# A change to a kernel

A Trainium2 kernel in Tile. Each change is traced through the code before it is run; then its result is given, and at the end why.

## The inputs

From the reference program:

~~~python
D_MODEL = 2048
BATCH = 1
SEQ = 256
DEPTH = 1
N_META = 16
D_MIX = 2 * D_MODEL
D_CONV = D_MIX // 2
CONV_GROUPS = 16
SHORT_CONV_W = 3
D_SSM = D_MIX - D_CONV
SSM_HEAD_DIM = 64
SSM_HEADS = D_SSM // SSM_HEAD_DIM
SSM_GROUPS = 8
SSM_HEADS_PER_GROUP = SSM_HEADS // SSM_GROUPS
SSM_STATE = 128
SSM_CONV_W = 4
CHUNK = 128
SSD_FRONT_PAD = CHUNK - N_META
D_XBC = D_SSM + 2 * SSM_GROUPS * SSM_STATE
D_IN_PROJ = 3 * D_CONV + D_SSM + D_XBC + SSM_HEADS
D_FF = 4 * D_MODEL
EPS = 1e-6
DT_MIN = 1e-3
DT_MAX = 1e-1
kernel_name = "hymba_shortconv_ssd_hybrid_layer"
_first_inputs = setup_inputs
_narrow_inputs = setup_inputs
~~~

The reference program's inputs, by name, type and shape:

~~~text
x: float32 [1, 256, 2048]
meta_tokens: float32 [16, 2048]
w_in: float32 [1, 2048, 12320]
short_conv_w: float32 [1, 3, 2048]
conv_norm_g: float32 [1, 2048]
ssm_conv_w: float32 [1, 4, 4096]
ssm_conv_b: float32 [1, 4096]
dt_bias: float32 [1, 32]
a_log: float32 [1, 32]
d_skip: float32 [1, 32]
ssm_norm_g: float32 [1, 2048]
w_out: float32 [1, 4096, 2048]
pre_mix_g: float32 [1, 2048]
post_mix_g: float32 [1, 2048]
pre_mlp_g: float32 [1, 2048]
post_mlp_g: float32 [1, 2048]
w_ff1: float32 [1, 2048, 8192]
w_ff2: float32 [1, 8192, 2048]
~~~

## The kernel

This version passes the check below. Parts that the changes do not touch are left out, as marked.

~~~python
from contextlib import ExitStack, nullcontext
import numpy as np
import concourse.bass as bass
import concourse.tile as tile
from concourse import mybir
from concourse._compat import with_exitstack
F32 = mybir.dt.float32
F32R = mybir.dt.float32r
AF = mybir.ActivationFunctionType
ALU = mybir.AluOpType
AX = mybir.AxisListType
P = 128
D = 2048
SEQ = 256
META = 16
T = SEQ + META
KD = D // P
DFF = 4 * D
NFF = DFF // P
NCONV = 16
TAIL = 3
FL = {(1,0,2):(0,1),(1,1,0):(2,3)}
TCARGS = dict(schedule_with_timeline_sim=True)
NGRP = 8
EPS = 1e-6
O_B, O_C, O_V, O_Z, O_X = 0, 2048, 4096, 6144, 8192
O_SB, O_SC, O_DT = 10240, 11264, 12288
V_G0, V_GCN, V_GSN, V_SCW, V_CW, V_CB, V_DSK, V_DTB, V_AL, V_G2 = (
    0, 16, 32, 48, 96, 224, 256, 272, 273, 274)
NV = 290
C_ID, C_MASK, C_REP, C_SEL, C_M4, C_HOT, C_NS = (
    0, 128, 256, 384, 392, 396, 402)
NCST = 786
def bc(ap, axis, shape):
    return ap.unsqueeze(axis).broadcast_to(shape)
@with_exitstack
def hymba_layer(ctx: ExitStack, tc: tile.TileContext, ht, x, meta, vec, cst, g1, g3,
                w_in, w_out, w_ff1, w_ff2, out):
    nc = tc.nc
    PSUM = bass.MemoryType.PSUM
# ... lines 41 to 46 left out
    const = ctx.enter_context(tc.tile_pool(name="const", bufs=1))
    ring = ctx.enter_context(tc.tile_pool(name="ring", bufs=3))
    raws = ctx.enter_context(tc.tile_pool(name="raws", bufs=3, side="right"))
    yctx = ctx.enter_context(ExitStack())
    ybuf = yctx.enter_context(tc.tile_pool(name="ybuf", bufs=1, side="right"))
    nctx = ctx.enter_context(ExitStack())
    nrm = nctx.enter_context(tc.tile_pool(name="nrm", bufs=1, side="right"))
    pm = ctx.enter_context(tc.tile_pool(name="pm", bufs=4, space=PSUM))
    pa = ctx.enter_context(tc.tile_pool(name="pa", bufs=3, space=PSUM))
    pn = ctx.enter_context(tc.tile_pool(name="pn", bufs=1, space=PSUM))
    def banks(i):
        if i % 2 == 0:
            return [pm.tile([P, 512], F32, tag="mm", name="mm") for _ in range(4)]
        return ([pa.tile([P, 512], F32, tag="aux", name="mm") for _ in range(3)]
                + [pn.tile([P, 512], F32, tag="n", name="mm")])
    def auxbank():
        return pa.tile([P, 512], F32, tag="aux", name="aux")
    def rsqrt(r, v, t, u, meanwhile=None):
        act(t, v, AF.Sqrt)
        if meanwhile:
            meanwhile()
        else:
            ts(u, v, -0.5, None, op0=ALU.mult)
        nc.vector.reciprocal(r, t)
        mul(t, r, r)
        mul(t, t, u)
        stt(r, t, 1.5, r, op0=ALU.add, op1=ALU.mult)
    aux, clock = [], [0]
    def later(delay, fn):
        aux.append((clock[0] + delay, fn))
    def chain(steps):
        if steps:
            (delay, fn), rest = steps[0], steps[1:]
            def run():
                fn()
                chain(rest)
            later(delay, run)
    def pump():
        clock[0] += 1
        due = [a for a in aux if a[0] <= clock[0]]
        if due:
            first = min(due, key=lambda a: a[0])
            aux.remove(first)
            first[1]()
    def drain():
        while aux:
            pump()
    def kp(w, k0, nk, c0, n):
        return w[k0 * P:(k0 + nk) * P, c0:c0 + n].rearrange("(k p) n -> p k n", p=P)
# ... lines 96 to 99 left out
    pieces = []
# ... lines 101 to 110 left out
    base_out = len(pieces)
# ... lines 112 to 114 left out
    base_ff2 = len(pieces)
    pieces += [(2, [(0, 1024, kp(w_ff2, k, 2, 1024 * h, 1024))]) for h in range(2) for k in k_ff]
    parts = {}
    def fetch(i, which=("raw", "wh", "wl")):
        nk = pieces[i][0]
        got = []
        for t, d, n in (("raw", F32, 3), ("wh", F32R, 3), ("wl", F32R, 2)):
            if t not in which:
                continue
            if t == "raw":
                pool = raws
            elif i == base_ff1 - 1:
                pool, n = last, 1
            elif t == "wl" and i >= base_out + 2 and i % 3 == (1 if i < base_ff1 else 2):
                pool, n = wl3, 1
            else:
                pool = ring
            tile_ = pool.tile([P, 2048], d, tag=t, name=t, bufs=n)
            got.append(tile_.rearrange("p (k n) -> p k n", k=nk))
        return got
    def rows_in(i, raw, ks):
        for lo, hi, src in pieces[i][1]:
            nc.sync.dma_start(raw[:, ks, lo:hi], src[:, ks])
    def halve(raw, wh, wl, ks):
        nc.scalar.copy(wh[:, ks], raw[:, ks])
        nc.vector.tensor_sub(wl[:, ks], raw[:, ks], wh[:, ks])
    seven, sums = {}, {}
    def add_up(i):
        if i not in seven or i in sums:
            return
        raw = fetch(i, ("raw",))[0]
        rows_in(i, raw, slice(0, 2))
        t, th, tl = seven[i]()
        nc.vector.tensor_sub(t[:, 0:2], raw[:, :, 512:], raw[:, 0].rearrange("p (a n) -> p a n", a=2))
        nc.vector.tensor_sub(t[:, 2], raw[:, 1, 512:], t[:, 0])
        nc.vector.tensor_sub(t[:, 3], raw[:, 1, :512], t[:, 2])
        for half in (slice(0, 2), slice(2, 4)):
            nc.scalar.copy(th[:, half], t[:, half])
        nc.vector.tensor_sub(tl, t, th)
        sums[i] = (raw, th, tl)
    def load(i):
        if i >= len(pieces) or i in parts:
            return
        nk, ff1 = pieces[i][0], base_ff1 <= i < base_ff2
        if i in seven:
            add_up(i)
            raw, th, tl = sums[i]
            wh, wl = fetch(i, ("wh", "wl"))
            halve(raw, wh, wl, slice(1, 2))
            nc.scalar.copy(wh[:, 0, :512], raw[:, 0, :512])
            nc.vector.tensor_sub(wl[:, 0, :512], raw[:, 0, :512], wh[:, 0, :512])
            parts[i] = (wh, wl)
            return
        raw, wh, wl = fetch(i)
        rows_in(i, raw, slice(0, nk))
        for k in range(0, nk, 1 if ff1 else nk // 2):
            if ff1:
                g = vcol(V_G2 + (i - base_ff1) % 4 * 4 + k)
                act(wh[:, k], raw[:, k], AF.Copy, scale=g)
                stt(wl[:, k], raw[:, k], g, wh[:, k].bitcast(F32), op0=ALU.mult, op1=ALU.subtract)
            elif i < base_out + 2:
                halve(raw, wh, wl, slice(k, k + nk // 2))
            else:
                nc.scalar.copy(wh[:, k], raw[:, k])
        if not ff1 and i >= base_out + 2:
            nc.vector.tensor_sub(wl, raw, wh)
        parts[i] = (wh, wl)
    def piece(i):
        for d in range(3):
            load(i + d)
        return parts[i]
    vec_sb = const.tile([P, NV], F32, name="vec_sb")
    cst_sb = const.tile([P, NCST], F32, name="cst_sb")
    ident = cst_sb[:, C_ID:C_ID + P]
    ones = const.tile([P, P], F32, name="ones")
    nc.vector.memset(ones, 1.0)
    nsel = nrm.tile([P, 6, 64], F32R, name="nsel")
    hot = nrm.tile([P, 6, P], F32R, name="hot")
    rhl = nrm.tile([P, SEQ], F32R, name="rhl")
    def vcol(i):
        return vec_sb[:, i:i + 1]
    yt = [ybuf.tile([P, 2, SEQ], F32, tag=f"y{i}", name=f"y{i}") for i in range(16)]
    def scratch(tag, dtype=F32):
        t = nrm.tile([P, 2, SEQ], dtype, tag=tag, name=tag)
        return t.rearrange("p a b -> p (a b)")
    quarters = {}
    def sumsq(q, y2, rows):
        sq, sqh, sql = scratch("sq"), scratch("sqh", F32R), scratch("sql", F32R)
# ... lines 203 to 208 left out
        def products():
            if q not in quarters:
                quarters[q] = [pn.tile([P, 512], F32, tag="n", name="nps"), 0]
# ... lines 212 to 222 left out
    def norm_rows(q):
        ps = quarters[q][0]
        v = scratch("nv")[:64, :SEQ]
        rt = scratch("nr")[:64]
        r, t = rt[:, :SEQ], rt[:, SEQ:]
        ts(v, ps[:64, :SEQ], EPS, None, op0=ALU.add)
        rsqrt(r, v, t, v)
        nc.vector.tensor_copy(rhl[:64], r)
        nc.vector.tensor_sub(rhl[32:64], r[32:64], rhl[32:64])
    def norm_apply(q, i):
        rb = auxbank()
        if i < 2:
            y2, gcol, slots = yt[2 * q + i], V_GCN + 4 * q + 2 * i, (2 * i, 2 * i + 1)
        else:
            y2, gcol, slots = yt[8 + 2 * q + i - 2], V_GSN + 4 * q + 2 * (i - 2), (2 + i,)
        for n, slot in enumerate(slots):
            mm(rb[:, n * SEQ:(n + 1) * SEQ], lhsT=hot[:, slot], rhs=rhl, start=True, stop=True)
        for t in range(2):
            n = t if i < 2 else 0
            stt(y2[:, t], y2[:, t], vcol(gcol + t), rb[:, n * SEQ:(n + 1) * SEQ],
                op0=ALU.mult, op1=ALU.mult)
    with ExitStack() as p1:
        xxp = p1.enter_context(tc.tile_pool(name="xxp", bufs=1))
        xp = p1.enter_context(tc.tile_pool(name="xp", bufs=1, side="right"))
        sp = p1.enter_context(tc.tile_pool(name="sp", bufs=1))
        XX = [xxp.tile([P, 2, T], F32R, name=f"XX{k}") for k in range(KD)]
        XH, XL = ([x[:, i] for x in XX] for i in range(2))
        R0 = xp.tile([P, T], F32, name="R0")
        R0sq = xp.tile([P, T], F32, name="R0sq")
        dtt = xp.tile([P, 4, 32], F32, name="dtt")
        hlx = xp.tile([P, 2, P], F32, name="hlx")
        ah = xp.tile([P, 2, 4, P], F32R, name="ah")
        ecs = xp.tile([P, 2, 32], F32, name="ecs")
        carry = xp.tile([P, 32], F32, name="carry")
        xs0 = sp.tile([P, 2, T], F32, tag="xs", name="hs0", bufs=2)
        hs = [xs0[:, 0], xs0[:, 1]] + [yt[k].rearrange("p a b -> p (a b)")[:, :T] for k in range(2, KD)]
        wdt = sp.tile([P, 2, 256], F32, tag="xd", name="wdt").rearrange("p a b -> p (a b)")
        warm = xp.tile([P, 1], F32, name="warm")
        act(warm, ones[:, 0:1], AF.Square)
        nc.sync.dma_start(vec_sb[:, :V_GCN], vec[:, :V_GCN])
        rq = xp.tile([P, 3, 3], F32, name="rq")
        def split_input(k):
            if k % 4 == 0:
                first.append(fetch(k // 4))
                parts[k // 4] = first[-1][1:]
            one = slice(k % 4, k % 4 + 1)
            nc.sync.dma_start(hs[k], ht[k * P:(k + 1) * P, :])
            rows_in(k // 4, first[-1][0], one)
            halve(*first[-1], one)
            act(XH[k], hs[k], AF.Copy, scale=vcol(V_G0 + k))
            stt(XL[k], hs[k], vcol(V_G0 + k), XH[k].bitcast(F32), op0=ALU.mult, op1=ALU.subtract)
            if k == 8:
                nc.sync.dma_start(vec_sb[:, V_GCN:], vec[:, V_GCN:])
                nc.sync.dma_start(cst_sb, cst)
        first = []
        def norm_input(k):
            xg = sp.tile([P, T], F32, tag="acc", name="xg", bufs=3)
            stt(xg, hs[k], vcol(V_G0 + k), R0, op0=ALU.mult, op1=ALU.mult)
            nc.scalar.copy(XH[k], xg)
            nc.vector.tensor_sub(XL[k], xg, XH[k])
        def input_norms():
            v, r, t = rq[:, 0], rq[:, 1], rq[:, 2]
            nc.vector.memset(v, 0.0)
            for i, (src, n) in enumerate(((meta, META), (x[:P], P), (x[P:], P))):
                xn = raws.tile([P, 2048], F32, tag="raw", name="xn")[:n]
                nc.sync.dma_start(xn, src)
                act(xn, xn, AF.Square, accum_out=v[:n, i:i + 1])
            ts(v, v, 1.0 / D, EPS, op0=ALU.mult, op1=ALU.add)
            rsqrt(r, v, t, v)
            dg = sp.tile([P, T], F32, tag="th", name="dg", bufs=2)
            ps = auxbank()
            for i, (lo, n) in enumerate(((0, META), (META, P), (META + P, P))):
                ts(dg[:n, lo:lo + n], ident[:n, :n], r[:n, i:i + 1], None, op0=ALU.mult)
                mm(ps[:, lo:lo + n], lhsT=ones[:n], rhs=dg[:n, lo:lo + n], start=True, stop=True)
            nc.scalar.copy(R0, ps[:, :T])
            act(R0sq, R0, AF.Square)
        def small(tag, dtype=F32):
            if tag not in ("e", "d", "sts"):
                return scratch(tag, dtype)
            shape = [P, 2, 256] if tag == "sts" else [P, 4, P]
            t = sp.tile(shape, dtype, tag=tag, name="dt_" + tag, bufs=2 if tag == "d" else 1)
            return t.rearrange("p a b -> p (a b)")
        dts = {}
        def dt_proj():
# ... lines 307 to 321 left out
            dts["dv"] = dv
        def dt_softplus(step):
            if step == 0:
                dts.update(zip(("e", "s", "q", "p", "dt"),
# ... lines 326 to 343 left out
        def dt_decay():
# ... lines 345 to 349 left out
            an = sp.tile([32, 1], F32, tag="an", name="an")
# ... lines 351 to 359 left out
            dl = sp.tile([32, 32], F32, tag="dl", name="dl")
# ... lines 361 to 379 left out
        def dt_stack():
# ... lines 381 to 389 left out
            for c in range(2):
# ... lines 391 to 393 left out
                for lo, hi, src in ((0, 32, ahf), (32, 64, alo)):
                    mul(ah[lo:hi, c], bc(src[lo:hi, cs], 1, [32, 4, P]),
                                         bc(m4[lo:hi], 2, [32, 4, P]))
                for lo, hi in ((64, 96), (96, 128)):
                    nc.vector.tensor_copy(ah[lo:hi, c], bc(m4[lo:hi], 2, [32, 4, P]))
        def dt_consts():
            ts(vec_sb[:, V_CW:V_DSK], vec_sb[:, V_CW:V_DSK], 0.5, None, op0=ALU.mult)
            nc.vector.tensor_copy(nsel.rearrange("p i m -> p (i m)"), cst_sb[:, C_NS:C_NS + 384])
            for i in range(6):
                nc.vector.tensor_copy(hot[:, i], cst_sb[:, C_HOT + i:C_HOT + i + 1].broadcast_to([P, P]))
            nc.vector.memset(rhl.bitcast(F32), 0.0)
        pers = p1.enter_context(tc.tile_pool(name="pers", bufs=1))
        xem, bmt = [], []
        for i in range(2):
            a = pers.tile([P, 256], F32, name=f"xem{i}")
            b = pers.tile([P, P], F32, name=f"bmt{i}")
            nc.gpsimd.memset(a, 0.0)
            nc.gpsimd.memset(b, 0.0)
            xem.append(a)
            bmt.append(b)
        def conv4(ps, ft, width, off, dst):
            n = off + width
            raw = sp.tile([P, T], F32, tag="ev", name="ev", bufs=2)
            nc.scalar.copy(raw[:, :n], ps)
            acc = sp.tile([P, T], F32, tag="acc", name="acc", bufs=3)[:, :width]
            th = sp.tile([P, T], F32, tag="th", name="th", bufs=2)[:, :width]
# ... lines 420 to 428 left out
        def silu2(dst, z):
            th = sp.tile([P, T], F32, tag="th", name="th", bufs=2)
            act(th[:, :SEQ], z, AF.Tanh, scale=0.5)
            stt(dst, th[:, :SEQ], 1.0, z, op0=ALU.add, op1=ALU.mult)
        def first_gate(g, t):
            mul(sz[g][:, t], sz[g][:, t], R0[:, META:])
            silu2(sz[g][:, t], sz[g][:, t])
        def heads(ap):
            return ap.rearrange("p (h d) -> p h d", h=4)
        def ssd(g, xs, bf, cf):
            xe, bm = xem[g % 2], bmt[g % 2]
            sel = cst_sb[:, C_SEL + g:C_SEL + g + 1]
            xd = sp.tile([P, 2, 256], F32, tag="xd", name="xd")
            xe1 = sp.tile([P, 256], F32, tag="xe1", name="xe1")
            b1 = sp.tile([P, P], F32, tag="b1", name="b1")
            cb = sp.tile([P, 2, P], F32, tag="cb", name="cb")
            sts = sp.tile([P, 2, 256], F32, tag="sts", name="sts")
            yk = sp.tile([P, 2, 256], F32, tag="e", name="yk")
            ds = []
            got = {}
            def dts_of(i, n):
                return bc(dtt[:n, i, 4 * g:4 * g + 4], 2, [n, 4, 64])
            def flip_x():
                t1 = auxbank()
                for c in range(2):
                    for t in range(2):
                        tr(t1[:, (2 * c + t) * P:(2 * c + t + 1) * P],
                           xs[:, t, META + P * c:META + P * (c + 1)], ident)
                for c in range(2):
                    mul(heads(xd[:, c]), heads(t1[:, c * 256:(c + 1) * 256]), dts_of(c, P))
                mul(heads(xe1), heads(t1[:, 0:256]), dts_of(2, P))
            def flip_b():
                t2 = auxbank()
                for t in range(2):
                    tr(t2[:META, t * P:(t + 1) * P], xs[:, t, :META], ident)
                tr(t2[:META, 256:384], bf[:, :META], ident)
                tr(t2[:, 384:512], bf[:, META:META + P], ident)
                mul(heads(xe[:META]), heads(t2[:META, 0:256]), dts_of(3, META))
                nc.scalar.copy(bm[:META], t2[:META, 256:384])
                nc.scalar.copy(b1, t2[:, 384:512])
            def c_times_b():
                cbp = auxbank()
                for c in range(2):
                    mm(cbp[:, c * P:(c + 1) * P], lhsT=bf[:, META + P * c:META + P * (c + 1)],
                       rhs=cf[:, P * c:P * (c + 1)], start=True, stop=True)
                mul(cb, cbp[:, :256].rearrange("p (a b) -> p a b", a=2),
                    bc(cst_sb[:, C_MASK:C_MASK + P], 1, [P, 2, P]))
            def states():
                s_ = auxbank()
                mm(s_[:, 0:256], lhsT=bm, rhs=xe, start=True, stop=True)
                mm(s_[:, 256:512], lhsT=b1, rhs=xe1, start=True, stop=True)
                nc.scalar.copy(sts[:, 0], s_[:, 0:256])
                mul(heads(sts[:, 1]), heads(sts[:, 0]), bc(carry[:, 4 * g:4 * g + 4], 2, [P, 4, 64]))
                nc.vector.tensor_add(sts[:, 1], sts[:, 1], s_[:, 256:512])
            def within(c):
                def run():
                    lg = sp.tile([P, P], F32R, tag="lg", name="lg", bufs=2)
                    ts(lg, hlx[:, c], sel, None, op0=ALU.mult)
                    def products():
                        pd = auxbank()
                        mm(pd, lhsT=lg, rhs=ah[:, c].rearrange("p r l -> p (r l)"), start=True, stop=True)
                        d_ = sp.tile([P, 4, P], F32, tag="d", name="d_", bufs=2)
                        df = d_.rearrange("p r l -> p (r l)")
                        ts(df, pd, 0.0, None, op0=ALU.min)
                        act(df, df, AF.Exp)
                        ds.append(d_)
                        mul(d_, d_, bc(cb[:, c], 1, [P, 4, P]))
                    later(1, products)
                return run
            def from_start():
                po = auxbank()
                for c in range(2):
                    mm(po[:, 256 * c:256 * (c + 1)], lhsT=cf[:, P * c:P * (c + 1)], rhs=sts[:, c],
                       start=True, stop=True)
                for c in range(2):
                    mul(heads(yk[:, c]), heads(po[:, 256 * c:256 * (c + 1)]),
                        bc(ecs[:, c, 4 * g:4 * g + 4], 2, [P, 4, 64]))
            def outputs(c):
                if c == 0:
                    got["y"] = auxbank()
                for t in range(2):
                    for j in range(2):
                        r = 2 * t + j
                        mm(got["y"][64 * j:64 * (j + 1), t * 256 + c * P:t * 256 + (c + 1) * P],
                           lhsT=xd[:, c, r * 64:(r + 1) * 64], rhs=ds[c][:, r], start=True, stop=True)
            def flip_y():
                yo = auxbank()
                for c in range(2):
                    for t in range(2):
                        tr(yo[:, t * 256 + c * P:t * 256 + (c + 1) * P], yk[:, c, t * P:(t + 1) * P], ident)
                y2 = yt[8 + g]
                nc.vector.tensor_add(y2, y2, yo.rearrange("p (t l) -> p t l", t=2))
                stt(y2, sz.pop(g), 0.5, y2, op0=ALU.mult, op1=ALU.mult)
            def gate():
                y2 = yt[8 + g]
                for t in range(2):
                    stt(y2[:, t], xs[:, t, META:], vcol(V_DSK + 2 * g + t),
                        got["y"][:, t * SEQ:(t + 1) * SEQ], op0=ALU.mult, op1=ALU.add)
            def norm():
                sumsq(g // 2, yt[8 + g], (4 + g % 2,))
            chain([(5, flip_x), (1, flip_b), (1, c_times_b), (1, within(0)),
                   (1, states), (1, within(1)), (1, from_start), (1, lambda: outputs(0)), (1, lambda: outputs(1)),
                   (0, gate), (1, flip_y), (1, norm)])
        def product(o, wh, wl, k, f, kk, lo, both):
            fs = slice(f * P, (f + 1) * P)
            n, last = T - lo, kk == KD - 1
            if both:
                mm(o[:, :2 * n].rearrange("p (i t) -> p i t", i=2), lhsT=wh[:, k, fs], rhs=XX[kk][:, :, lo:],
                   start=(kk == 0), stop=False)
            else:
                mm(o[:, :n], lhsT=wh[:, k, fs], rhs=XH[kk][:, lo:], start=(kk == 0), stop=False)
                mm(o[:, :n], lhsT=wh[:, k, fs], rhs=XL[kk][:, lo:], start=False, stop=False)
            mm(o[:, :n], lhsT=wl[:, k, fs], rhs=XH[kk][:, lo:], start=False, stop=last)
        def whole(dst, ps):
            nc.scalar.copy(dst, ps[:, SEQ:])
            nc.vector.tensor_add(dst, dst, ps[:, :SEQ])
        t_lo = {"z": META, "b": META, "c": META - 2, "v": META - 2}
        for gi, (kind, idx) in enumerate(groups):
# ... lines 547 to 549 left out
            if kind == "s":
                xs = sp.tile([P, 2, T], F32, tag="xs", name="xs", bufs=2)
                bf = sp.tile([P, T], F32, tag="bf", name="bf", bufs=2)
                cf = sp.tile([P, SEQ], F32, tag="cf", name="cf", bufs=2)
            elif kind == "z":
                for g in (2 * idx, 2 * idx + 1):
                    sz[g] = sp.tile([P, 2, SEQ], F32, tag="sz", name="sz", bufs=2)
            elif kind == "c":
                cs_t = sp.tile([P, 4, SEQ + 2], F32, tag="cs", name="cs_t")
            for j in range(4):
# ... lines 560 to 562 left out
                if gi > 0 or j == 3:
                    for d in range(3):
                        load(4 * gi + j + d)
                if gi == 1 and j == 1:
                    input_norms()
                    nc.sync.dma_start(wdt.rearrange("p (k n) -> p k n", k=KD), kp(w_in, 0, KD, O_DT, 32))
                wh, wl = parts[4 * gi + j]
                if gi == 4:
                    for k in range(4 * j, 4 * j + 4):
                        norm_input(k)
                fmajor = gi > 0 or j == 3
                if not fmajor:
                    for k in range(4):
                        for f in range(4):
                            product(ps[f], wh, wl, k, f, 4 * j + k, META, False)
                for f in range(4):
# ... lines 579 to 606 left out
                    elif kind == "v":
                        ft = 4 * idx + f
                        q = sp.tile([P, T], F32, tag="ev", name="q", bufs=2)[:, :SEQ + 2]
# ... lines 610 to 614 left out
                    else:
                        yy = yt[2 * idx + f // 2][:, f % 2]
                        gate = o
                        if both:
                            gate = sp.tile([P, T], F32, tag="ev", name="gate", bufs=2)[:, :SEQ]
# ... lines 620 to 632 left out
    wl3 = ctx.enter_context(tc.tile_pool(name="wl3", bufs=1))
    h2p = ctx.enter_context(tc.tile_pool(name="h2p", bufs=1, reuse_waits="tile"))
    jit = ctx.enter_context(tc.tile_pool(name="jit", bufs=3))
    left = ctx.enter_context(tc.tile_pool(name="left", bufs=1))
    def tok_stationary(base, korder, src, parity, dst, gain, ssq, r, tail, done, between, late=None, sixth=None,
                       fast=((), ()), mixp=None, half_gain=None):
        npc = len(korder)
        split, mixed = {}, {}
        for h in range(2):
            for i in fast[h]:
                seven[base + npc * h + i] = room
        def prep(i):
            if i <= 2 * npc:
                load(base + i)
            if i >= 2 * npc or i in split:
                return
            yh = jit.tile([P, 2, SEQ], F32R, tag="jh", name="jh")
            yl = jit.tile([P, 2, SEQ], F32R, tag="jl", name="jl")
            s = src[korder[i % npc] // 2]
            nc.scalar.copy(yh, s)
            nc.vector.tensor_sub(yl, s, yh)
            split[i] = (yh, yl)
            if base + i in seven:
                a11, a21, a12, a22 = (s[:, k, P * b:P * (b + 1)] for k in range(2) for b in range(2))
                a = left.tile([P, 4, P], F32, tag="junk", name="js")
                ah_, al_ = mixes()
                nc.vector.tensor_add(a[:, 0], a21, a22)
                nc.vector.tensor_sub(a[:, 1], a[:, 0], a11)
                nc.vector.tensor_sub(a[:, 2], a11, a21)
                nc.vector.tensor_sub(a[:, 3], a12, a[:, 1])
                nc.scalar.copy(ah_, a)
                nc.vector.tensor_sub(al_, a, ah_)
                mixed[i] = (ah_, al_)
        def products(o, h, i, blk, nb):
            ns, bs = slice(512 * nb, 512 * (nb + 1)), slice(blk * P, (blk + 1) * P)
            wh, wl = parts[base + npc * h + i]
            yh, yl = split[npc * h + i]
            for k in range(2):
                first, last = i == 0 and k == 0, i == npc - 1 and k == 1
                mm(o, lhsT=yh[:, k, bs], rhs=wh[:, k, ns], start=first, stop=False)
                mm(o, lhsT=yh[:, k, bs], rhs=wl[:, k, ns], start=False, stop=False)
                mm(o, lhsT=yl[:, k, bs], rhs=wh[:, k, ns], start=False, stop=last)
        def mixes():
            got = mixp().rearrange("p (i k t) -> p i k t", i=2, k=4)
            return got[:, 0], got[:, 1]
        def seven_products(d, x, h, i, first, last):
            wh, wl = parts[base + npc * h + i]
            _, th, tl = sums[base + npc * h + i]
            yh, yl = split[npc * h + i]
            ah_, al_ = mixed[npc * h + i]
            def w(k, nb):
                return wh[:, k, 512 * nb:512 * (nb + 1)], wl[:, k, 512 * nb:512 * (nb + 1)]
            def y(k, blk):
                return yh[:, k, blk * P:(blk + 1) * P], yl[:, k, blk * P:(blk + 1) * P]
            def a(j):
                return ah_[:, j], al_[:, j]
            def t(j):
                return th[:, j], tl[:, j]
            for o, (lh, ll), (rh, rl) in ((x[0], y(0, 0), w(0, 0)), (d[0], y(1, 0), w(1, 0)), (x[1], a(0), t(0)),
                                          (x[3], a(2), t(1)), (d[1], a(3), w(1, 1)), (x[2], a(1), t(2)),
                                          (d[2], y(1, 1), t(3))):
                own = any(o is b for b in x)
                mm(o, lhsT=lh, rhs=rh, start=first and own, stop=False)
                mm(o, lhsT=lh, rhs=rl, start=False, stop=False)
                mm(o, lhsT=ll, rhs=rh, start=False, stop=last and own)
                pump()
        def part(h, blk, nb):
            return dst[blk][:, 512 * (2 * h + nb):512 * (2 * h + nb + 1)]
        def spread_shared(x, h):
            add = nc.vector.tensor_add
            e11, e12, e21, e22 = (part(h, blk, nb) for blk in range(2) for nb in range(2))
            nc.scalar.copy(e11, x[0])
            nc.scalar.copy(e22, x[1])
            add(e12, e11, x[2])
            add(e21, e12, x[3])
            add(e12, e12, e22)
            add(e22, e21, e22)
        def shared_late(four):
            _, hi, lo = room()
            for j, blk in ((0, 0), (1, 1)):
                nc.scalar.copy(hi[:, j], part(1, blk, 1))
                nc.vector.tensor_sub(lo[:, j], part(1, blk, 1), hi[:, j])
                later(3 + j, lambda j=j, blk=blk: [mm(four[2 * blk + 1], lhsT=idr, rhs=e[:, j], start=False, stop=False)
                                                  for e in (hi, lo)])
        def leave(o, h, blk, nb):
            i = 2 * h + nb
            ns = slice(512 * i, 512 * (i + 1))
# ... lines 720 to 732 left out
                def last_gain():
                    mul(dst[blk][:, ns], o, gain[i])
                rstd(r[:, blk:blk + 1], blk, (lambda: late.append(last_gain)) if late == [blk] else last_gain)
        for h in range(2):
# ... lines 737 to 741 left out
            for i in range(n):
                if sixth and h == 0 and i == 6:
                    gain = sixth()
                for d in range(3):
                    prep(npc * h + i + d)
                add_up(base + npc * h + i + 3)
                if i in fast[h]:
                    if i == fast[h][0]:
                        shared = banks(parity + h + 1)
                    seven_products(four, shared, h, i, i == fast[h][0], i == fast[h][-1])
                    continue
                for blk in range(2):
# ... lines 754 to 774 left out
    def square_sum(ap, total):
        junk = left.tile([P, 512], F32, tag="junk", name="junk")
        act(junk, ap, AF.Square, accum_out=total)
    def mean_square(v, sums):
        nc.vector.reduce_sum(v, sums, axis=AX.X)
        ts(v, v, 1.0 / D, EPS, op0=ALU.mult, op1=ALU.add)
    def rstd(dst, blk, meanwhile=None):
        rsqrt(dst, *(rv[:, blk, i:i + 1] for i in range(3)), meanwhile)
    def room(n=3):
        return [h2p.tile([P, 2048], d, tag=f"h2{c}", name=n_).rearrange("p (k n) -> p k n", k=4)
                for c, (n_, d) in enumerate((("t", F32), ("th", F32R), ("tl", F32R))[:n])]
    def mixp():
        return h2p.tile([P, 1024], F32R, tag="h23", name="mix")
    idr = left.tile([P, P], F32R, name="idr")
    nc.vector.tensor_copy(idr, ident)
    hres = left.tile([P, 2, D], F32, name="hres")
    ssq = left.tile([P, 3, 2, 4], F32, name="ssq")
    rr = left.tile([P, 3, 2], F32, name="rr")
    rv = left.tile([P, 2, 3], F32, name="rv")
    rg = left.tile([P, 1024], F32, tag="rg", name="rg")
    R2, dg2 = rg[:, :SEQ], rg[:, SEQ:2 * SEQ].rearrange("p (b t) -> p b t", b=2)
    xpool = ExitStack()
    last = xpool.enter_context(tc.tile_pool(name="last", bufs=1))
    xr = xpool.enter_context(tc.tile_pool(name="xr", bufs=1))
    xt = [xr.tile([P, D], F32, name=f"xt{blk}") for blk in range(2)]
    for blk in range(2):
        nc.scalar.dma_start(xt[blk], x[blk * P:(blk + 1) * P, :])
    def first_gain():
        drain()
        nctx.close()
        gains = xpool.enter_context(tc.tile_pool(name="gains", bufs=1))
        g1t = gains.tile([P, D], F32, name="g1t")
        nc.scalar.dma_start(g1t, g1.partition_broadcast(P).rearrange("p a b -> p (a b)"))
        return [g1t[:, 512 * i:512 * (i + 1)] for i in range(4)]
    flips, H2 = {}, {}
    def residual(blk, cs=range(4)):
        r = rr[:, 0, blk:blk + 1]
        for c in cs:
            step = P if (blk, c) == (1, 0) else 512
            for lo in range(512 * c, 512 * (c + 1), step):
                ns = slice(lo, lo + step)
                end = stt(hres[:, blk, ns], hres[:, blk, ns], r, xt[blk][:, ns], op0=ALU.mult, op1=ALU.add)
        return end
    def flip(blk, c):
        tp = flips[blk][c].rearrange("p (k t) -> p k t", k=4)
        bs = slice(blk * P, (blk + 1) * P)
        hi, lo = (H2[c][:, :, i, bs] for i in range(2))
        for k in range(4):
            flips["last"] = tr(tp[:, k], hres[:, blk, (4 * c + k) * P:(4 * c + k + 1) * P], ident)
        step = 1 if (blk, c) == (1, 0) else 4
        for k in range(0, 4, step):
            ks = slice(k, k + step)
            end_act = nc.scalar.copy(hi[:, ks], tp[:, ks])
            end_dve = nc.vector.tensor_sub(lo[:, ks], tp[:, ks], hi[:, ks])
        return end_act, end_dve
    def open_h2():
        yctx.close()
        for c in range(4):
            H2[c] = h2p.tile([P, 4, 2, SEQ], F32R, tag=f"h2{c}", name=f"h2{c}")
        flips[0] = banks(0)
    def between(blk, nb, i):
        for c in FL.get((blk, nb, i), ()):
            if not flips:
                open_h2()
            flip(0, c)
        return flips.pop("last", None)
    late = [1]
    tok_stationary(base_out, k_out, yt, 0, [hres[:, 0], hres[:, 1]], None, ssq[:, 0], rr[:, 0], TAIL,
                   lambda blk: blk or residual(blk), between, late, first_gain, ((7, 10), (2, 6, 10)), mixp)
# ... lines 844 to 846 left out
    def first_products(blk, j):
        bs = slice(blk * P, (blk + 1) * P)
        wh, wl = parts[base_ff1 + j]
        for k in range(4):
            hi, lo = (H2[j][:, k, i, bs] for i in range(2))
            mm(start[blk], lhsT=hi, rhs=wh[:, k], start=(j + k == 0), stop=False)
            mm(start[blk], lhsT=hi, rhs=wl[:, k], start=False, stop=False)
            mm(start[blk], lhsT=lo, rhs=wh[:, k], start=False, stop=(j + k == 6))
# ... lines 855 to 866 left out
    hbp = ctx.enter_context(tc.tile_pool(name="hbp", bufs=1, reuse_waits="tile"))
    hb = [hbp.tile([P, 2, SEQ], F32, tag=f"h{i}", name=f"h{i}") for i in range(NFF // 2)]
    def second_norm():
        for blk in range(2):
# ... lines 871 to 875 left out
        def spread():
            r2p = auxbank()
            for blk in range(2):
                mm(r2p[:, blk * P:(blk + 1) * P], lhsT=ones, rhs=dg2[:, blk], start=True, stop=True)
            nc.scalar.copy(R2, r2p[:, :SEQ])
        later(3, spread)
    tctx = ctx.enter_context(ExitStack())
    tpool = tctx.enter_context(tc.tile_pool(name="tpool", bufs=2))
    def second(ft, o):
        t_ = tpool.tile([P, SEQ], F32, tag="t", name="t_")
        if ft < 4:
            stt(t_, o, 0.0, R2, op0=ALU.max, op1=ALU.mult)
        else:
            nc.scalar.copy(t_, o[:, SEQ:])
            nc.vector.tensor_add(t_, t_, o[:, :SEQ])
            stt(t_, t_, 0.0, R2, op0=ALU.max, op1=ALU.mult)
        act(hb[ft // 2][:, ft % 2], t_, AF.Square)
# ... lines 893 to 904 left out
    def first_flip(blk):
        flat = left.tile([P, 512], F32, tag="junk", name="flat")
        nc.scalar.copy(flat, start[blk])
        def run():
            for f in range(4):
                tr(start[2 + f // 2][:, f % 2 * SEQ + blk * P:f % 2 * SEQ + (blk + 1) * P],
                   flat[:, f * P:(f + 1) * P], ident)
            if blk == 1:
                later(1, lambda: [second(f, start[2 + f // 2][:, f % 2 * SEQ:(f % 2 + 1) * SEQ]) for f in range(4)])
            else:
                first_flip(1)
        later(2, run)
    first_flip(0)
    for n in range(1, 16):
        ps = banks(n)
        for j in range(4):
            wh, wl = piece(base_ff1 + 4 * n + j)
            for f in range(4):
                fs = slice(f * P, (f + 1) * P)
                o = ps[f]
                for k in range(4):
# ... lines 926 to 933 left out
    fgp = ctx.enter_context(tc.tile_pool(name="fgp", bufs=1, side="right"))
    fg = [fgp.tile([P, D], F32, name=f"fg{blk}") for blk in range(2)]
    half = left.tile([P, 1024], F32, tag="rg", name="g3h")
    def g3_half(h):
        nc.scalar.dma_start(half, g3[:, 1024 * h:1024 * (h + 1)].partition_broadcast(P).rearrange("p a b -> p (a b)"))
        return [half[:, 512 * (i % 2):512 * (i % 2 + 1)] for i in range(4)]
    def result(blk):
        r = rr[:, 2, blk:blk + 1]
        for nb in range(4):
            ns = slice(512 * nb, 512 * (nb + 1))
            stt(fg[blk][:, ns], fg[blk][:, ns], r, hres[:, blk, ns], op0=ALU.mult, op1=ALU.add)
            nc.sync.dma_start(out[blk * P:(blk + 1) * P, ns], fg[blk][:, ns])
    tok_stationary(base_ff2, k_ff, hb, 0, fg, None, ssq[:, 2], rr[:, 2], 3, result, lambda *a: None,
                   fast=(range(4, 29, 4), range(2, 27, 4)), mixp=mixp, half_gain=g3_half)
def _constants():
    c = np.zeros((P, NCST), np.float32)
    p = np.arange(P)
    c[p, C_ID + p] = 1.0
    c[:, C_MASK:C_MASK + P] = np.where(p[None, :] >= p[:, None], 1.0, 0.0)
    c[p % 32, C_REP + p] = 1.0
    for g in range(NGRP):
        c[:, C_SEL + g] = (p % 32) // 4 == g
    for r in range(4):
        c[:, C_M4 + r] = (p % 32) % 4 == r
    for i in range(6):
        c[:, C_HOT + i] = (p % 32 == i) & (p < 64)
        for m in (i, 32 + i):
            c[:, C_NS + 64 * i + m] = 1.0 / 128 if i < 4 else 1.0 / 256
    return c
def kernel(**inputs):
# ... lines 964 to 966 left out
    def cols(v):
        return np.asarray(v).reshape(-1, P).T
    vec = np.concatenate([
# ... lines 970 to 975 left out
        np.tile(a["dt_bias"][0], 4)[:, None], np.tile(a["a_log"][0], 4)[:, None],
# ... lines 977 to 991 left out
    nc = bacc.Bacc("TRN2", target_bir_lowering=False, num_devices=1, dynamic_dma_scratch_size=256)
    args = [nc.dram_tensor(n, v.shape, F32, kind="ExternalInput").ap() for n, v in arrays.items()]
    args.append(nc.dram_tensor("out", (SEQ, D), F32, kind="ExternalOutput").ap())
# ... lines 995 to 999 left out
~~~

## The check

Each version is built for the chip and then run in the instruction-level simulator with its race detector on. The run must end, and the outputs must be finite and agree with the reference within bounds. A version can fail by a data race, a semaphore race, a deadlock, NaN or inf, wrong values, a read of memory that it has not written, or a refusal by the build. The simulator fills memory that was never written with NaN and refuses most reads of bytes that still belong to an earlier tile. Tile gives a tile its slot at its first write; tiles of one tag take their slots in the order in which the code first writes them, while other ready work may be reordered; a deadlock over slots is found when the kernel is built.

## Change 1, to the kernel above

~~~diff
--- before.py
+++ after.py
@@ -47,6 +47,7 @@
     const = ctx.enter_context(tc.tile_pool(name="const", bufs=1))
     ring = ctx.enter_context(tc.tile_pool(name="ring", bufs=3))
     raws = ctx.enter_context(tc.tile_pool(name="raws", bufs=3, side="right"))
+    dram = ctx.enter_context(tc.tile_pool(name="dram", bufs=1, space=bass.MemoryType.DRAM))
     yctx = ctx.enter_context(ExitStack())
     ybuf = yctx.enter_context(tc.tile_pool(name="ybuf", bufs=1, side="right"))
     nctx = ctx.enter_context(ExitStack())
@@ -138,31 +139,46 @@
     def halve(raw, wh, wl, ks):
         nc.scalar.copy(wh[:, ks], raw[:, ks])
         nc.vector.tensor_sub(wl[:, ks], raw[:, ks], wh[:, ks])
-    seven, sums = {}, {}
-    def add_up(i):
-        if i not in seven or i in sums:
+    OUT7 = [(7, 9, 11, 13), (2, 4, 6, 8, 10)]
+    FF7 = [range(2, 29, 2), range(2, 27, 2)]
+    order7 = [base + 32 // (2 if base == base_out else 1) * h + i
+              for base, sets in ((base_out, OUT7), (base_ff2, FF7)) for h in range(2) for i in sets[h]]
+    seven, begun, pres, todo = set(order7), {}, [], list(order7)
+    def ahead(step):
+        if step == 0:
+            if not todo:
+                return
+            i = todo.pop(0)
+            begun[i] = pres[-1].tile([P, 2048], F32, tag="pre", name="pre")
+            (_, _, src), = pieces[i][1]
+            nc.gpsimd.dma_start(begun[i].rearrange("p (k n) -> p k n", k=2), src)
+            begun["last"] = i
             return
-        raw = fetch(i, ("raw",))[0]
-        rows_in(i, raw, slice(0, 2))
-        t, th, tl = seven[i]()
-        nc.vector.tensor_sub(t[:, 0:2], raw[:, :, 512:], raw[:, 0].rearrange("p (a n) -> p a n", a=2))
-        nc.vector.tensor_sub(t[:, 2], raw[:, 1, 512:], t[:, 0])
-        nc.vector.tensor_sub(t[:, 3], raw[:, 1, :512], t[:, 2])
-        for half in (slice(0, 2), slice(2, 4)):
-            nc.scalar.copy(th[:, half], t[:, half])
-        nc.vector.tensor_sub(tl, t, th)
-        sums[i] = (raw, th, tl)
+        i = begun.get("last")
+        if i is None:
+            return
+        w11, w12, w21, w22 = (begun[i][:, 512 * j:512 * (j + 1)] for j in range(4))
+        if step == 1:
+            nc.vector.tensor_sub(w11, w12, w11)
+            nc.vector.tensor_sub(w12, w22, w12)
+        else:
+            nc.vector.tensor_sub(w22, w22, w11)
+            nc.vector.tensor_sub(w21, w21, w22)
+            kept = dram.tile([P, 2048], F32, name=f"u{i}")
+            nc.gpsimd.dma_start(kept, begun[i])
+            begun[i], begun["last"] = kept, None
     def load(i):
         if i >= len(pieces) or i in parts:
             return
         nk, ff1 = pieces[i][0], base_ff1 <= i < base_ff2
         if i in seven:
-            add_up(i)
-            raw, th, tl = sums[i]
-            wh, wl = fetch(i, ("wh", "wl"))
-            halve(raw, wh, wl, slice(1, 2))
-            nc.scalar.copy(wh[:, 0, :512], raw[:, 0, :512])
-            nc.vector.tensor_sub(wl[:, 0, :512], raw[:, 0, :512], wh[:, 0, :512])
+            tiles = [t.rearrange("p k n -> p (k n)")[:, :1536] for t in fetch(i)]
+            raw, wh, wl = tiles
+            (_, _, src), = pieces[i][1]
+            nc.sync.dma_start(raw[:, :512], src[:, 0, :512])
+            nc.sync.dma_start(raw[:, 512:], src[:, 1])
+            nc.scalar.copy(wh, raw)
+            nc.vector.tensor_sub(wl, raw, wh)
             parts[i] = (wh, wl)
             return
         raw, wh, wl = fetch(i)
@@ -184,7 +200,7 @@
             load(i + d)
         return parts[i]
     vec_sb = const.tile([P, NV], F32, name="vec_sb")
-    cst_sb = const.tile([P, NCST], F32, name="cst_sb")
+    cst_sb = const.tile([P, C_NS], F32, name="cst_sb")
     ident = cst_sb[:, C_ID:C_ID + P]
     ones = const.tile([P, P], F32, name="ones")
     nc.vector.memset(ones, 1.0)
@@ -261,6 +277,7 @@
         act(warm, ones[:, 0:1], AF.Square)
         nc.sync.dma_start(vec_sb[:, :V_GCN], vec[:, :V_GCN])
         rq = xp.tile([P, 3, 3], F32, name="rq")
+        ns_sb = scratch("sq")[:, :NCST - C_NS]
         def split_input(k):
             if k % 4 == 0:
                 first.append(fetch(k // 4))
@@ -273,7 +290,8 @@
             stt(XL[k], hs[k], vcol(V_G0 + k), XH[k].bitcast(F32), op0=ALU.mult, op1=ALU.subtract)
             if k == 8:
                 nc.sync.dma_start(vec_sb[:, V_GCN:], vec[:, V_GCN:])
-                nc.sync.dma_start(cst_sb, cst)
+                nc.sync.dma_start(cst_sb, cst[:, :C_NS])
+                nc.sync.dma_start(ns_sb, cst[:, C_NS:])
         first = []
         def norm_input(k):
             xg = sp.tile([P, T], F32, tag="acc", name="xg", bufs=3)
@@ -398,11 +416,12 @@
                     nc.vector.tensor_copy(ah[lo:hi, c], bc(m4[lo:hi], 2, [32, 4, P]))
         def dt_consts():
             ts(vec_sb[:, V_CW:V_DSK], vec_sb[:, V_CW:V_DSK], 0.5, None, op0=ALU.mult)
-            nc.vector.tensor_copy(nsel.rearrange("p i m -> p (i m)"), cst_sb[:, C_NS:C_NS + 384])
+            nc.vector.tensor_copy(nsel.rearrange("p i m -> p (i m)"), ns_sb)
             for i in range(6):
                 nc.vector.tensor_copy(hot[:, i], cst_sb[:, C_HOT + i:C_HOT + i + 1].broadcast_to([P, P]))
             nc.vector.memset(rhl.bitcast(F32), 0.0)
         pers = p1.enter_context(tc.tile_pool(name="pers", bufs=1))
+        pres.append(p1.enter_context(tc.tile_pool(name="pre1", bufs=2, side="right")))
         xem, bmt = [], []
         for i in range(2):
             a = pers.tile([P, 256], F32, name=f"xem{i}")
@@ -567,6 +586,10 @@
                     input_norms()
                     nc.sync.dma_start(wdt.rearrange("p (k n) -> p k n", k=KD), kp(w_in, 0, KD, O_DT, 32))
                 wh, wl = parts[4 * gi + j]
+                if gi >= 8:
+                    n = 4 * (gi - 8) + j
+                    if n < 63:
+                        ahead(n % 3)
                 if gi == 4:
                     for k in range(4 * j, 4 * j + 4):
                         norm_input(k)
@@ -635,12 +658,20 @@
     jit = ctx.enter_context(tc.tile_pool(name="jit", bufs=3))
     left = ctx.enter_context(tc.tile_pool(name="left", bufs=1))
     def tok_stationary(base, korder, src, parity, dst, gain, ssq, r, tail, done, between, late=None, sixth=None,
-                       fast=((), ()), mixp=None, half_gain=None):
+                       fast=((), ()), half_gain=None):
         npc = len(korder)
         split, mixed = {}, {}
-        for h in range(2):
-            for i in fast[h]:
-                seven[base + npc * h + i] = room
+        line = [npc * h + i for h in range(2) for i in fast[h]]
+        ut, th, tl, mixes = room()
+        def sums_in(n):
+            if n < len(line):
+                nc.sync.dma_start(ut, begun[base + line[n]])
+        def sums_split(n):
+            if n < len(line):
+                for half in (slice(0, 1024), slice(1024, 2048)):
+                    nc.scalar.copy(th[:, half], ut[:, half])
+                    nc.vector.tensor_sub(tl[:, half], ut[:, half], th[:, half])
+                sums_in(n + 1)
         def prep(i):
             if i <= 2 * npc:
                 load(base + i)
@@ -655,7 +686,7 @@
             if base + i in seven:
                 a11, a21, a12, a22 = (s[:, k, P * b:P * (b + 1)] for k in range(2) for b in range(2))
                 a = left.tile([P, 4, P], F32, tag="junk", name="js")
-                ah_, al_ = mixes()
+                ah_, al_ = (mixes[:, line.index(i) % 2, j] for j in range(2))
                 nc.vector.tensor_add(a[:, 0], a21, a22)
                 nc.vector.tensor_sub(a[:, 1], a[:, 0], a11)
                 nc.vector.tensor_sub(a[:, 2], a11, a21)
@@ -672,29 +703,27 @@
                 mm(o, lhsT=yh[:, k, bs], rhs=wh[:, k, ns], start=first, stop=False)
                 mm(o, lhsT=yh[:, k, bs], rhs=wl[:, k, ns], start=False, stop=False)
                 mm(o, lhsT=yl[:, k, bs], rhs=wh[:, k, ns], start=False, stop=last)
-        def mixes():
-            got = mixp().rearrange("p (i k t) -> p i k t", i=2, k=4)
-            return got[:, 0], got[:, 1]
         def seven_products(d, x, h, i, first, last):
             wh, wl = parts[base + npc * h + i]
-            _, th, tl = sums[base + npc * h + i]
             yh, yl = split[npc * h + i]
             ah_, al_ = mixed[npc * h + i]
-            def w(k, nb):
-                return wh[:, k, 512 * nb:512 * (nb + 1)], wl[:, k, 512 * nb:512 * (nb + 1)]
+            def w(j):
+                return wh[:, 512 * j:512 * (j + 1)], wl[:, 512 * j:512 * (j + 1)]
             def y(k, blk):
                 return yh[:, k, blk * P:(blk + 1) * P], yl[:, k, blk * P:(blk + 1) * P]
             def a(j):
                 return ah_[:, j], al_[:, j]
             def t(j):
-                return th[:, j], tl[:, j]
-            for o, (lh, ll), (rh, rl) in ((x[0], y(0, 0), w(0, 0)), (d[0], y(1, 0), w(1, 0)), (x[1], a(0), t(0)),
-                                          (x[3], a(2), t(1)), (d[1], a(3), w(1, 1)), (x[2], a(1), t(2)),
-                                          (d[2], y(1, 1), t(3))):
+                return th[:, 512 * j:512 * (j + 1)], tl[:, 512 * j:512 * (j + 1)]
+            for j, (o, (lh, ll), (rh, rl)) in enumerate((
+                    (x[1], a(0), t(0)), (x[3], a(2), t(1)), (d[2], y(1, 1), t(2)), (x[2], a(1), t(3)),
+                    (d[1], a(3), w(2)), (x[0], y(0, 0), w(0)), (d[0], y(1, 0), w(1)))):
                 own = any(o is b for b in x)
                 mm(o, lhsT=lh, rhs=rh, start=first and own, stop=False)
                 mm(o, lhsT=lh, rhs=rl, start=False, stop=False)
                 mm(o, lhsT=ll, rhs=rh, start=False, stop=last and own)
+                if j == 3:
+                    sums_split(line.index(npc * h + i) + 1)
                 pump()
         def part(h, blk, nb):
             return dst[blk][:, 512 * (2 * h + nb):512 * (2 * h + nb + 1)]
@@ -708,7 +737,7 @@
             add(e12, e12, e22)
             add(e22, e21, e22)
         def shared_late(four):
-            _, hi, lo = room()
+            hi, lo = (e.rearrange("p (j n) -> p j n", j=4) for e in (th, tl))
             for j, blk in ((0, 0), (1, 1)):
                 nc.scalar.copy(hi[:, j], part(1, blk, 1))
                 nc.vector.tensor_sub(lo[:, j], part(1, blk, 1), hi[:, j])
@@ -744,7 +773,9 @@
                     gain = sixth()
                 for d in range(3):
                     prep(npc * h + i + d)
-                add_up(base + npc * h + i + 3)
+                if npc * h + i == max(0, line[0] - 3):
+                    sums_in(0)
+                    sums_split(0)
                 if i in fast[h]:
                     if i == fast[h][0]:
                         shared = banks(parity + h + 1)
@@ -780,11 +811,10 @@
         ts(v, v, 1.0 / D, EPS, op0=ALU.mult, op1=ALU.add)
     def rstd(dst, blk, meanwhile=None):
         rsqrt(dst, *(rv[:, blk, i:i + 1] for i in range(3)), meanwhile)
-    def room(n=3):
-        return [h2p.tile([P, 2048], d, tag=f"h2{c}", name=n_).rearrange("p (k n) -> p k n", k=4)
-                for c, (n_, d) in enumerate((("t", F32), ("th", F32R), ("tl", F32R))[:n])]
-    def mixp():
-        return h2p.tile([P, 1024], F32R, tag="h23", name="mix")
+    def room():
+        ut, th, tl, mix = (h2p.tile([P, 2048], d, tag=f"h2{c}", name=n)
+                           for c, (n, d) in enumerate((("ut", F32), ("th", F32R), ("tl", F32R), ("mix", F32R))))
+        return ut, th, tl, mix.rearrange("p (s i k t) -> p s i k t", s=2, i=2, k=4)
     idr = left.tile([P, P], F32R, name="idr")
     nc.vector.tensor_copy(idr, ident)
     hres = left.tile([P, 2, D], F32, name="hres")
@@ -840,7 +870,7 @@
         return flips.pop("last", None)
     late = [1]
     tok_stationary(base_out, k_out, yt, 0, [hres[:, 0], hres[:, 1]], None, ssq[:, 0], rr[:, 0], TAIL,
-                   lambda blk: blk or residual(blk), between, late, first_gain, ((7, 10), (2, 6, 10)), mixp)
+                   lambda blk: blk or residual(blk), between, late, first_gain, OUT7)
     drain()
     flips[1] = banks(1)
     start = banks(0)
@@ -881,6 +911,7 @@
         later(3, spread)
     tctx = ctx.enter_context(ExitStack())
     tpool = tctx.enter_context(tc.tile_pool(name="tpool", bufs=2))
+    pres.append(tctx.enter_context(tc.tile_pool(name="pre2", bufs=1, side="right")))
     def second(ft, o):
         t_ = tpool.tile([P, SEQ], F32, tag="t", name="t_")
         if ft < 4:
@@ -919,6 +950,8 @@
         ps = banks(n)
         for j in range(4):
             wh, wl = piece(base_ff1 + 4 * n + j)
+            if j != 1:
+                ahead((0, 0, 1, 2)[j])
             for f in range(4):
                 fs = slice(f * P, (f + 1) * P)
                 o = ps[f]
@@ -944,7 +977,7 @@
             stt(fg[blk][:, ns], fg[blk][:, ns], r, hres[:, blk, ns], op0=ALU.mult, op1=ALU.add)
             nc.sync.dma_start(out[blk * P:(blk + 1) * P, ns], fg[blk][:, ns])
     tok_stationary(base_ff2, k_ff, hb, 0, fg, None, ssq[:, 2], rr[:, 2], 3, result, lambda *a: None,
-                   fast=(range(4, 29, 4), range(2, 27, 4)), mixp=mixp, half_gain=g3_half)
+                   fast=FF7, half_gain=g3_half)
 def _constants():
     c = np.zeros((P, NCST), np.float32)
     p = np.arange(P)
@@ -989,7 +1022,7 @@
         "w_ff1": np.ascontiguousarray(a["w_ff1"][0]),
         "w_ff2": np.ascontiguousarray(a["w_ff2"][0]),
     }
-    nc = bacc.Bacc("TRN2", target_bir_lowering=False, num_devices=1, dynamic_dma_scratch_size=256)
+    nc = bacc.Bacc("TRN2", target_bir_lowering=False, num_devices=1, dynamic_dma_scratch_size=1024)
     args = [nc.dram_tensor(n, v.shape, F32, kind="ExternalInput").ap() for n, v in arrays.items()]
     args.append(nc.dram_tensor("out", (SEQ, D), F32, kind="ExternalOutput").ap())
     with tile.TileContext(nc, **TCARGS) as tc:
~~~

### Trace

1. Hunks in order.
 - A DRAM pool `dram` is added, bufs=1.
 - `add_up` goes. `ahead(step)` builds weight sums in `pre` tiles by gpsimd DMA and stores them to DRAM tiles `u{i}`. `seven` is now fixed from the start.
 - `load` of a `seven` piece fetches 1536 columns.
 - `cst_sb` shrinks to 402 columns; the 384 NS columns go to `ns_sb`, nrm tag "sq".
 - Pools `pre1` (2 x 8192 B) and `pre2` (8192 B), both side right.
 - `ahead` calls are added in the phase 1 loop and the ff1 loop.
 - `tok_stationary` calls `room()` once for ut/th/tl/mix (tags h20..h23); `sums_in`/`sums_split` refill ut, th and tl; the mix tile has two slots.
 - `seven_products` is reordered; `shared_late` uses th/tl.
 - Fast lists become OUT7 and FF7; the scratch size goes 256 to 1024.

2. Which pieces. `32 // (2 if base == base_out else 1) * h` gives 16h for out and 32h for ff2. That matches npc=16 (4096/256) and npc=32. Counts are 4+5+14+13 = 36. In phase 1, gi runs 8..23 over 24 groups (12288/512), so n runs 0..63 and `n < 63` gives 21 whole triples; n=62 is step 2. In ff1, n=1..15 gives j=0: step 0, j=2: step 1, j=3: step 2, so 15 more. 21+15=36, so every piece has its DRAM tile before use. The 9 out pieces are the first 9 popped, all finished in phase 1.

3. Algebra. Old: t0=w12-w11, t1=w22-w12, t2=w22-t0, t3=w21-t2. New: w11<-w12-w11 = t0. Then w12<-w22-w12 = t1, with w12 still original when t0 was formed. Then w22<-w22-w11 = t2 and w21<-w21-w22 = t3. The stored order is t0,t1,t3,t2. Products use `d[2], y(1,1), t(2)` (t3) and `x[2], a(1), t(3)` (t2): both match. Each in-place write has exactly the element positions of its input, and fp32 `tensor_tensor` has no two-port mode (the Trainium skill's VectorE page), so the overlap is harmless.

4. Raw weights. `raw[:, :512]` is w11 and `raw[:, 512:]` (1024 wide) is w21,w22, so w(0)=w11, w(1)=w21, w(2)=w22. Old pairs were x0:w11, d0:w21, d1:w22; new ones the same. Columns 1536.. of raw are not written, but `tiles` cuts every reader to 1536. Could the generic `products` read such a two-dimensional part? Only if a `seven` piece is not fast; both sets come from OUT7/FF7. Piece 13 of h=0 in out would be such a case if the tail of 3 also applied to h=0. The lines setting n are left out; the FL keys and `part(1, ...)` point to the tail being h=1 only. Open, slight.

5. Early `seven`. Phase 1 loads reach base_out+1 and the last ff1 pieces reach base_ff2+1. The smallest fast indices are 7 and 2, so neither takes the new branch earlier than intended.

6. DRAM tiles. Do 36 names share one slot with bufs=1? `xem0`/`xem1` are both live in a bufs=1 pool with only `name` distinct, so the name gives the tag. `sums_in` on sync reads the tile that gpsimd wrote. The queues do not order this; the dependency through the tile makes sync wait for the full completion count, which the Trainium skill's DMA page says means that the data has landed. Closed.

7. `pre` slots. Load DMA, two subtractions, two subtractions, store, then release. pre1 has 2 slots and one triple in flight in code order; pre2 has 1 slot and its next first write comes after the store. The gpsimd queue never waits on something behind itself. fp32 to fp32 means no cast, and neither side is PSUM.

8. Descriptors. [128,2,1024] is 256 runs, 16 per engine plus one; the store has 8 KiB rows. At 16 B, 1024 B hold 64 descriptors per partition, so 17 fit. The builder's exact rule is not shown.

9. th/tl/ut reuse. At i=4 (out) `sums_in(0)`, `sums_split(0)`, then `sums_in(1)`. At piece 7, j=0..3 consume t(0)..t(3), then `sums_split(1)` overwrites th/tl, then `sums_in(2)`. Piece 9 reads set 1. For a middle piece, h=1 i=2 is line index 4 and reads set 4, loaded at index 3. The last: `sums_split(9)` has n=len and does nothing. For ff2, line[0]=2 gives trigger 0. Every overwrite follows its readers in code order.

10. Mix slots. `prep(i+2)` runs at step i before its products. With fast pieces at least 2 apart it writes index m+1, the other slot from m; m-1 was consumed two steps earlier. The size is 2*2*4*128=2048. Fine.

11. H2 versus room. The out `room()` tiles have their last sums use at h=1 i=10; `shared_late` then uses th/tl. `open_h2` writes the same tags from the tail, as it did after the old tiles. `shared_late` can no longer collide with sums because none remain. The ff2 tiles are first written after ff1's last H2 reads.

12. PSUM. x[0..3] each occur once per piece, with `start=first and own`. The d banks were started by piece 0. The first fast piece of ff2 h=0 moves from 4 to 2 and takes `banks(1)`, the set of ff1 n=15. `second` draws from tpool, so its late calls should have run before tctx closes; the closing lines are left out. Out h=0's last fast moves to 13, leaving two pieces before h=1 takes that set; the spread's timing is left out.

13. Space, bytes per partition. Phase 1: const 3328, ring 40960, raws 24576, ybuf 32768, xxp 34816, xp 8288, sp 38400 as printed, pers 3072, pre1 16384 = 202592 plus nrm. The limit is a little under 229376-1024=228352, so nrm may be about 25,600. The passing version in the out phase held const 4864, ring, raws, ybuf, wl3 8192, h2p 32768, jit 12288, left 23200, last 16384, xr 16384 = 212384 plus nrm, within 229120; hence nrm is at most 16736. It fits by at least about 8,800, unless left-out lines add sp tags. ff1: 145312+65536+2048+8192=221088. The end: 210848+16384=227232. Both fit.

14. `ns_sb`. It is written by DMA at k=8 and read in `dt_consts`, width 384 = 6*64. The tile shares bufs=1 tag "sq" with `sumsq` and perhaps with `small(...)` calls. `sumsq` products need nsel, so they come after `dt_consts`. If a dt step drew "sq" before `dt_consts` in code order, its slot would hang on a later read. The left-out dt lines decide; nothing printed shows that use. `cst_sb` readers end at C_HOT+6=402, exactly the new width.

15. Weighing. No printed line gives a fault. The riskiest new access is the refill of th/tl mid-piece, closed by `if j == 3:` after all four t products. Residual risks are the "sq" tag order and PSUM set timing (deadlock), and tight space (build). The forecast is a pass.

Verdict before the run: it passes the check (chance of passing: 73 in 100).

### Result

The version passed the check. It also gave the right result on a Trainium2 chip.

## Why change 1 passed

A near version deadlocked:

~~~text
DeadlockException: Deadlock detected!
Tile raw_8938 (needed by I-8941, InstDMACopy from kernel.py::138) is waiting for a slot of tag 'raw' (without tag= or offset=, a tile's tag is its name) of pool 'raws' (bufs=3); all of that tag's slots are held by raw_8573, raw_8750, raw_8868.
Tile wh_8751 (needed by I-8754, InstActivation from kernel.py::189) is waiting for a slot of tag 'wh' (without tag= or offset=, a tile's tag is its name) of pool 'ring' (bufs=3); all of that tag's slots are held by wh_8494, wh_8535, wh_8585.
If the tiles on a line above must be live at the same time, raise bufs= for their tag or give some of them another tag.
[cut]
~~~

From that version to this one:

~~~diff
--- before.py
+++ after.py
@@ -588,6 +588,7 @@
                 wh, wl = parts[4 * gi + j]
                 if gi >= 8:
-                    for step in ((0,), (1,), (2,))[(4 * (gi - 8) + j) % 3]:
-                        ahead(step)
+                    n = 4 * (gi - 8) + j
+                    if n < 63:
+                        ahead(n % 3)
                 if gi == 4:
                     for k in range(4 * j, 4 * j + 4):
~~~

`ahead` needs three calls per sum: step 0 loads a `pre` tile, steps 1 and 2 form the sums, and step 2 stores them and sets `begun[i], begun["last"] = kept, None`. Phase 1 makes 64 visits, n = 0 to 63. `if n < 63:` keeps 63, which is 21 whole triples. ff1 adds 15, and 9+14+13 = 36 pieces, so each `begun[i]` is a DRAM tile when `sums_in` reads it and no `pre1` tile outlives phase 1.

The near version also runs n = 63, and 63 % 3 = 0. That step 0 pops entry 21 of `order7`, piece `base_ff2 + 26`, into a `pre1` tile. The next `ahead` call is step 0 again, at ff1 n = 1, j = 0, and it replaces `begun["last"]`. Piece 26 is never summed or stored. Its `begun` entry stays an SBUF tile whose last reader is `sums_in` in the final stage, while `pre1` closes with `p1`.

Likely, later pools laid over those bytes wait for that release, the release waits for ff2 work, and that work needs the blocked loads. The message shows only the `raw` and `wh` waits of the jam and is cut, so it does not name the `pre` tile. The rule, one store per load before the pool closes, comes from the code.

The trace in hindsight. The forecast was right. Step 2 decided it: `n < 63` gives 21 triples, plus 15 makes 36. It did not ask what the 64th visit would do, and step 15 ranked the refill of `th`/`tl` as riskiest, whereas the near run failed over the trailing step 0. 

Step 6 guessed slot sharing from the names `xem0`/`xem1`. Steps 4, 12 and 14 left doubts on left-out lines, and steps 8 and 13 on the builder's scratch rule and unprinted `sp` tags. The pass settles these for the build and simulator: no slot deadlock, enough space, no wrong values. The chip run gave the right result too.

To carry over. When a multi-step job is spread over loop visits and its tile comes from a pool that closes after the loop, count visits modulo the steps. Check that the last visit does not begin a job whose remaining steps the next loop never runs.
